# A change to a kernel

A Trainium2 kernel in raw Bass. Each change is traced through the code before it is run; then its result is given, and at the end why.

## The inputs

From the reference program:

~~~python
D_MODEL = 2048
BATCH = 1
SEQ = 256
DEPTH = 1
DEC_BATCH = 8
DEC_SEQ = 16
PAST_LEN = 128
CHUNK = 64
HEAD_DIM = 128
FOX_HEADS = 8
FOX_WIDTH = FOX_HEADS * HEAD_DIM
GDN_HEADS = 8
GDN_DK = 128
GDN_DV = 128
GDN_QK_WIDTH = GDN_HEADS * GDN_DK
GDN_V_WIDTH = GDN_HEADS * GDN_DV
GDN_CONV_CH = 2 * GDN_QK_WIDTH + GDN_V_WIDTH
CONV_W = 4
MIX_WIDTH = FOX_WIDTH + GDN_V_WIDTH
IN_SPLITS = (FOX_WIDTH, FOX_WIDTH, FOX_WIDTH, FOX_HEADS,
             GDN_QK_WIDTH, GDN_QK_WIDTH, GDN_V_WIDTH, GDN_HEADS, GDN_HEADS, GDN_V_WIDTH)
IN_COLS = sum(IN_SPLITS)
QBLK = 128
D_FF = ((8 * D_MODEL + 3 * 256 - 1) // (3 * 256)) * 256
DEEPNORM_ALPHA = (2 * DEPTH) ** 0.25
DEEPNORM_BETA = (8 * DEPTH) ** -0.25
FGATE_BIAS_MEAN = 2.0
DT_MIN = 0.001
DT_MAX = 0.1
LN_EPS = 1e-5
RMS_EPS = 1e-6
L2_EPS = 1e-6
kernel_name = 'hybrid_fox_gdn_streaming_encoder_step'
~~~

The reference program's inputs, by name, type and shape:

~~~text
x_prompt: float32 [1, 256, 2048]
x_sample: float32 [8, 16, 2048]
cache_fox_k: float32 [1, 8, 128, 8, 128]
cache_fox_v: float32 [1, 8, 128, 8, 128]
cache_fox_logf: float32 [1, 8, 128, 8]
state_gdn: float32 [1, 8, 8, 128, 128]
state_gdn_conv: float32 [1, 8, 3, 3072]
ln_in_g: float32 [2048]
ln_in_b: float32 [2048]
w_in: float32 [1, 2048, 7192]
fox_f_bias: float32 [1, 8]
fox_norm_w: float32 [1, 128]
gdn_conv_w: float32 [1, 4, 3072]
gdn_a_log: float32 [1, 8]
gdn_dt_bias: float32 [1, 8]
gdn_norm_w: float32 [1, 128]
w_out: float32 [1, 2048, 2048]
ln_mix_g: float32 [1, 2048]
ln_mix_b: float32 [1, 2048]
ffn_w_gate: float32 [1, 2048, 5632]
ffn_w_up: float32 [1, 2048, 5632]
ffn_w_down: float32 [1, 5632, 2048]
ln_ffn_g: float32 [1, 2048]
ln_ffn_b: float32 [1, 2048]
~~~

## The kernel

This version passes the check below. Parts that the changes do not touch are left out, as marked.

~~~python
from contextlib import ExitStack
import numpy as np
import concourse.bass as bass
from concourse import mybir
F32 = mybir.dt.float32
F32R = mybir.dt.float32r
I32 = mybir.dt.int32
ALU = mybir.AluOpType
ACT = mybir.ActivationFunctionType
AX = mybir.AxisListType.X
P = 128
D = 2048
TT = 3
TOK = TT * P
HEADS = 8
HD = 128
NB = 8
NQ = 16
# ... lines 19 to 27 left out
TAP = 4
# ... lines 29 to 72 left out
C_ID, C_ONE, C_LP, C_LS, C_UP, C_US = (P * n for n in range(6))
C_MP = 6 * P
C_MS = C_MP + 2 * P
C_LV = C_MS + 2 * P
# ... lines 77 to 93 stand in the diff
EARLY_TURN_AT = 8
OUT_STORE_AT = 26
GDN_KIND = (1, 0, 2)
LEVEL_AT = (0, 17, 20, 23, 27, 31, 34)
LEVELS_DONE = 37
# ... lines 99 to 125 left out
def encoder_layer(nc, x_prompt, x_sample, cache_k, cache_v, cache_logf, state_gdn, state_conv, ln_in_g, ln_in_b,
# ... lines 127 to 132 left out
    def sem(name):
        if name not in sems:
            sems[name] = top.enter_context(nc.semaphore(name))
        return sems[name]
# ... lines 137 to 142 left out
        return sem(next(name for name, steps in GATE_STEPS.items() if step in steps))
    def gate_count(step):
        return next(steps.index(step) + 1 for steps in GATE_STEPS.values() if step in steps)
    def pool_wait(pool, event, value):
        pool.wait_ge(event, value)
        pool.sem_inc(sem("pool_waited"), 1)
    def sb(ctx, name, shape, dt=F32):
        return ctx.enter_context(nc.sbuf_tensor(name, shape, dt))
    with top:
# ... lines 152 to 159 left out
        bank = [top.enter_context(nc.psum_tensor(f"bank{n}", [P, 512], F32)) for n in range(8)]
        ident, ones = cn[:, C_ID:C_ID + P], cn[:, C_ONE:C_ONE + P]
# ... lines 162 to 168 left out
        nwf = sb(top, "nwf", [P, 1])
# ... lines 170 to 172 left out
        def loads(sp, g, slot, parts, first=False):
# ... lines 174 to 199 left out
        def split_act(act, g0, n, i=0, per=0, width=CW):
# ... lines 201 to 204 left out
            nc.scalar.activation(w_hi[:, g % RING, 0:width], raw[:, g % RAW, 0:width], ACT.Copy).then_inc(sem("w_high"), 1)
        def split_dve(dve, g0, n, i=0, per=0, width=CW):
            g = g0 + n
            dve.wait_ge(sem("w_high"), g + per * i + 1)
            nc.vector.tensor_tensor(w_lo[:, g % RING, 0:width], raw[:, g % RAW, 0:width],
                                    w_hi[:, g % RING, 0:width], ALU.subtract).then_inc(sem("w_split"), 1)
        def keep_act(act, g, kept):
            act.wait_ge(sem(f"w_loaded{g % RAW}"), landed(g, 0, 0, 0))
            nc.scalar.activation(kept_hi[:, kept, :], raw[:, g % RAW, :], ACT.Copy).then_inc(sem("w_high"), 1)
# ... lines 214 to 258 left out
        def wait_acc(eng, name, block, t, g_end):
            if t < TT - 1:
                eng.wait_ge(sem(name + "_done"), (TT - 1) * block + t + 1)
            else:
                eng.wait_ge(sem("w_used"), g_end)
# ... lines 264 to 279 left out
        def link(dve, ins):
            chain[0] += 1
            ins.then_inc(sem("dve_chain"), 1)
# ... lines 283 to 327 left out
        def ln_val_act(act, norm, k, xt, gbc):
# ... lines 329 to 331 left out
            nc.scalar.activation(xt[:, k % 2, :], bank[6 + k % 2][:, 0:TOK], ACT.Identity,
                                 scale=gbc[:, 0, k:k + 1], bias=gbc[:, 1, k:k + 1]).then_inc(sem("n_val"), 1)
# ... lines 334 to 357 left out
        def early_val_act(act, t, xt, gbc):
            act.wait_ge(sem("n_ps"), KD + t + 1)
            for k in range(EARLY):
                nc.scalar.activation(xt[:, t, k * P:(k + 1) * P], EARLY_BANK[t][:, k * P:(k + 1) * P], ACT.Identity,
                                     scale=gbc[:, 0, k:k + 1], bias=gbc[:, 1, k:k + 1]).then_inc(sem("n_val"), 1)
# ... lines 363 to 370 left out
        def load_gb(eng, gb, g, b):
            eng.dma_start(gb[0], g.partition_broadcast(P)).then_inc(sem("gb_in"), 16)
            eng.dma_start(gb[1], b.partition_broadcast(P)).then_inc(sem("gb_in"), 16)
# ... lines 374 to 391 left out
        with mid:
            mixF_hi = sb(mid, "mixF_hi", [P, HEADS, TOK], F32R)
            mixF_lo = sb(mid, "mixF_lo", [P, HEADS, TOK], F32R)
            with ExitStack() as entry:
                gb0w = sb(entry, "gb0w", [P, 2, D])
            mixG_hi = sb(mid, "mixG_hi", [P, HEADS, TOK], F32R)
            mixG_lo = sb(mid, "mixG_lo", [P, HEADS, TOK], F32R)
# ... lines 399 to 413 left out
            nwg2 = sb(mid, "nwg2", [P, 1])
            gbuf = sb(mid, "gbuf", [P, TT, CW])
            with ExitStack() as ctx:
# ... lines 417 to 438 left out
                def start_pool(pool):
                    pool.dma_start(ident, const_in[:, C_ID:C_ID + P]).then_inc(sem("consts"), 16)
# ... lines 441 to 454 left out
                    pool.dma_start(nwf[:], fox_norm_w.rearrange("a p -> p a")).then_inc(sem("small"), 16)
# ... lines 456 to 503 left out
                def start_pe(pe):
                    def turns():
# ... lines 506 to 517 left out
                    nc.tensor.transpose(bank[5][:, 0:2 * KD], lnrows[:], ident[0:2 * KD, 0:2 * KD])\
                        .then_inc(sem("gb0_ps"), 1)
                    pe.wait_ge(sem("x_in2_0"), 16)
                    for _ in range(WARM_IN):
                        nc.tensor.matmul(bank[4][:, 0:P], ident, ident, start=True, stop=True)
                    ln_turn_pe(pe, 0, 0), ln_turn_pe(pe, 0, 1)
                    gemm(pe, G_FOX, NP_IN, aT_hi, aT_lo, 0, GATES, ACC, "acc", 0, first=True, between=Course(turns()),
                         ready=lambda n: pe.wait_ge(sem("n_low"), n + 1))
            b3, b4, b5, b6, b7 = bank[3:8]
# ... lines 527 to 532 stand in the diff
                return x.rearrange("p (a x) -> p a x", a=2)[:, :, 0:P].rearrange("p a (j x) -> p a j x", j=4)[:, :, :, 0:NQ]
            def of_parity(ps):
# ... lines 535 to 537 left out
            def per_token(x, h, n=TT):
                return x[:, 0:n, bass.ds(h, 1)].broadcast_to([P, n, HD])
            with ExitStack() as ctx:
# ... lines 541 to 543 left out
                qkT = work_a[:, NB * HD:NB * HD + 2 * TOK].rearrange("p (a c) -> p a c", a=2)
# ... lines 545 to 549 left out
                sc = sb(ctx, "sc", [P, TT, 2 * P])
                nmax = sb(ctx, "nmax", [P, TT])
                den = sb(ctx, "den", [P, TT])
# ... lines 553 to 558 stand in the diff
                gbias = sb(ctx, "gbias", [P, 24])
                alog = sb(ctx, "alog", [P, HEADS])
# ... lines 561 to 574 left out
                def gates_pe(pe):
# ... lines 576 to 580 left out
                    def sums(col, pairs):
                        for j, (l, r) in enumerate(pairs):
                            ins = nc.tensor.matmul(sums_ps[:, col:col + r.free_size()], l, r,
# ... lines 584 to 596 left out
                def gates_act(act):
# ... lines 598 to 600 left out
                    nc.scalar.activation(mag[:], mag[:], ACT.Exp, scale=-1.0).then_inc(gate_event("emag"), 1)
                    act.wait_ge(gate_event("emag"), gate_count("emag"))
                    nc.scalar.activation(mag[:], mag[:], ACT.Ln, bias=1.0).then_inc(gate_event("lnmag"), 1)
                def beta_act(act):
                    nc.scalar.activation(beta[:], gate[:, :, 16:24], ACT.Tanh, scale=0.5).then_inc(gate_event("tanhb"), 1)
# ... lines 606 to 654 left out
                def fox_pe(pe, h, first=False):
                    later = FIRST_LATER if first else 0
                    def W(name):
                        pe.wait_ge(sem(name), h + 1)
# ... lines 659 to 673 left out
                    if first:
# ... lines 675 to 680 left out
                        nc.tensor.transpose(b5[0:ROWS, 0:P], neg[:], ident).then_inc(sem("f_neg_ps"), 1)
# ... lines 682 to 699 left out
                    nc.tensor.transpose(b7[:, 0:P], sc[:, 2, 0:P], ident).then_inc(sem("f_pT_ps1"), 1)
# ... lines 701 to 703 left out
                    nc.tensor.matmul(b5[:, 0:P], pT[:, 0, :], v[:, 0, :], start=True, stop=True)
                    nc.tensor.matmul(b5[:, P:2 * P], pT[:, 1, :], v[:, 0, :], start=True, stop=False)
                    nc.tensor.matmul(b5[:, P:2 * P], pT[:, 2, :], v[:, 1, :], start=False, stop=True)
                    nc.tensor.matmul(b5[:, 2 * P:3 * P], pT[:, 3, :], v[:, 2, :], start=True, stop=False)
                    W("f_pT1")
                    pe.wait_ge(sem("vc_in"), 16 * (h + 1))
                    for a, j, c in pairs():
# ... lines 711 to 723 stand in the diff
                        act.wait_ge(sem(name), h + 1)
                    if first:
# ... lines 726 to 729 left out
                    nc.scalar.activation(qT, b3[:, 0:TOK], ACT.Copy, scale=SCALE)
                    act.wait_ge(sem("zeros"), 1)
                    nc.scalar.activation(by_parity(qm[:]), of_parity(b3[:, 2 * P:TOK]), ACT.Copy, scale=SCALE)\
                        .then_inc(sem("f_qT"), 1)
                    if first:
                        yield 6
                        beta_act(act)
                        yield 9
                        decays_act(act)
# ... lines 739 to 744 stand in the diff
                        last = nc.scalar.activation(sc[:, t, 0:w], sc[:, t, 0:w], ACT.Exp, bias=nmax[:, t:t + 1],
                                                    accum_out=den[:, t:t + 1])
                    last.then_inc(sem("f_p"), 1)
# ... lines 748 to 754 stand in the diff
                def fox_dve(dve, h, first=False):
                    later = FIRST_LATER if first else 0
                    def W(name):
                        dve.wait_ge(sem(name), h + 1)
                    own = [0]
                    def after(ins):
                        own[0] += 1
                        ins.then_inc(sem("f_own"), 1)
                        dve.wait_ge(sem("f_own"), F_OWN * h + own[0])
# ... lines 764 to 775 left out
                    nc.vector.tensor_copy(kT, b4[:, 0:TOK]).then_inc(sem("f_kT"), 1)
# ... lines 777 to 782 left out
                    if first:
# ... lines 784 to 792 left out
                        last.then_inc(sem("f_neg"), 1)
                        yield 12
# ... lines 795 to 800 stand in the diff
                    nc.vector.tensor_tensor(fb[:, 1:5, :], key_rows, tiles(cn[:, C_MP:C_MP + 4 * P], 4),
                                            ALU.add).then_inc(sem("f_fb"), 1)
                    yield 10 + later
                    W("f_sp_ps"), W("f_fb")
                    nc.vector.scalar_tensor_tensor(
                        out=sc[:, 1, :], in0=b3[:, 0:2 * P], scalar=cfox[:, 1, bass.ds(h, 1)],
                        in1=fb[:, 1:3, :].rearrange("p a c -> p (a c)"), op0=ALU.add, op1=ALU.add)
                    nc.vector.scalar_tensor_tensor(
                        out=sc[:, 0, 0:P], in0=b3[:, 2 * P:3 * P], scalar=cfox[:, 0, bass.ds(h, 1)],
# ... lines 810 to 835 left out
                    after(last)
                    for t in range(TT):
                        last = nc.vector.scalar_tensor_tensor(
                            out=sc[:, t, 0:HD], in0=fo[:, t, :], scalar=1.0, in1=fo[:, t, :], op0=ALU.mult,
                            op1=ALU.mult, accum_out=fss[:, t:t + 1])
                    after(last)
                    after(nc.vector.tensor_scalar(fss[:], fss[:], 1.0 / HD, 1e-6, ALU.mult, ALU.add))
                    yield 32 + later
# ... lines 844 to 851 stand in the diff
                        in1=mixF_hi[:, bass.ds(h, 1), :], op0=ALU.mult, op1=ALU.subtract).then_inc(sem("f_mix"), 1)
                    assert own[0] == F_OWN
                def first_evac(act, t):
                    wait_acc(act, "acc", 0, t, G_FOX + NP_IN)
                    nc.scalar.activation(fbuf[:, t, :], bank[t][:, 0:3 * HD], ACT.Copy)
                    nc.scalar.activation(gate[:, t, :], bank[t][:, 3 * HD:GATES], ACT.Copy).then_inc(sem("acc_free"), 1)
                def fox_evac(act, h, t):
                    wait_acc(act, "acc", h, t, G_FOX + NP_IN * (h + 1))
                    nc.scalar.activation(fbuf[:, t, :], bank[t][:, 0:3 * HD], ACT.Copy)\
                        .then_inc(sem("acc_free"), 1)
                def gdn_evac(act, h, t):
                    wait_acc(act, "acc", HEADS + h, t, G_GDN + NP_IN * (h + 1))
                    nc.scalar.activation(gbuf[:, t, :], bank[t][:, :], ACT.Copy).then_inc(sem("acc_free"), 1)
# ... lines 865 to 874 stand in the diff
                def fox_pool(pool):
                    def load_cache(dst, src, h, name):
                        pool.dma_start(dst[:], src[0, :, :, bass.ds(h, 1), :].rearrange("b t o d -> t b (o d)"))\
                            .then_inc(sem(name), 16)
                    def load_keys(h):
                        for j in range(HD // SQUARE):
                            pool.dma_start(
                                kc[SQUARE * j:SQUARE * (j + 1), :, :].rearrange("p b (i q) -> p b i q", q=SQUARE),
                                cache_k[0, :, :, bass.ds(h, 1), SQUARE * j:SQUARE * (j + 1)]
                                .rearrange("b (i p) o q -> p b i (o q)", p=SQUARE)).then_inc(sem("kc_in"), 16)
# ... lines 885 to 948 left out
            with ExitStack() as ctx:
                early = sb(ctx, "early", [P, 3 * SEG * (NQ + 3)])
                ext = early[:].rearrange("p (a s q) -> p a s q", a=3, s=SEG)
                A, B = (early[:, n * TOK:(n + 1) * TOK].rearrange("p (t c) -> p t c", t=TT) for n in range(2))
# ... lines 953 to 956 left out
                R, vn, nv = (work_a[:, (3 + n) * TOK:(4 + n) * TOK].rearrange("p (t c) -> p t c", t=TT)
# ... lines 958 to 961 left out
                go = dec
# ... lines 963 to 990 left out
                def tl(x, t, c=P):
                    return x[:, t * c:(t + 1) * c]
                def last_head(h):
                    return isinstance(h, int)
# ... lines 995 to 998 left out
                def turn_bank(h):
                    return b6 if last_head(h) else b3
                def gdn_pe(pe, h):
                    def W(name):
                        pe.wait_ge(sem(name), h + 1)
                    def L(name, n, per_head):
                        pe.wait_ge(sem(name), per_head * h + n)
                    yield 2
                    pe.wait_ge(sem("acc_free"), TT * (HEADS + h + 1))
                    for p, a in enumerate(GDN_KIND):
# ... lines 1009 to 1021 stand in the diff
                    for t in range(TT):
# ... lines 1023 to 1025 left out
                    L("g_cv", 2, 3)
                    for t in range(TT):
                        last = nc.tensor.transpose(tl(b5, t), tl(gqT, t), ident)
                    last.then_inc(sem("g_tok_ps"), 1)
                    for n in range(1, LEVELS):
# ... lines 1031 to 1042 left out
                        if 1 << n > SQUARE:
                            nc.tensor.transpose(tl(b5, 1), U[:, 0, :], ident).then_inc(sem("g_Ta_ps"), 1)
# ... lines 1045 to 1116 left out
                    nc.tensor.matmul(tl(b3, 1), qkdT[:, 1, :], vn[:, 1, :], start=True, stop=True)\
                        .then_inc(sem("g_o_ps"), 1)
                    nc.tensor.matmul(b4[:, 0:P], ke[:, 1, :], vn[:, 1, :], start=True, stop=True)\
                        .then_inc(sem("g_S2_ps"), 1)
                    if last_head(h):
                        W("g_S2_ps")
                    else:
# ... lines 1124 to 1134 stand in the diff
                    def L(name, n, per_head):
                        act.wait_ge(sem(name), per_head * h + n)
                    yield 2
                    for p, a in enumerate(GDN_KIND):
                        yield 2 + p
                        L("g_raw_ps", p + 1, 3)
                        nc.scalar.activation(ext[:, a, :, 3:], cvb[p][:, 0:TOK].rearrange("p (s q) -> p s q", q=NQ),
                                             ACT.Copy).then_inc(sem("g_ext"), 1)
                        nc.scalar.activation(cv[:, a, :], cvb[p][:, 0:TOK], ACT.Copy,
                                             scale=cw[:, bass.ds((TAP - 1) * 24 + a * 8 + h, 1)])\
# ... lines 1145 to 1162 left out
                    for t in range(TT):
                        last = nc.scalar.activation(ke[:, t, :], tl(b6, t), ACT.Copy, scale=eR[:, t, bass.ds(h, 1)])
                    last.then_inc(sem("g_ke"), 1)
                    for t in range(TT):
                        last = nc.scalar.activation(decT[:, t, :], tl(grow, t), ACT.Relu, bias=Gc[:, t, bass.ds(h, 1)])
                    last.then_inc(sem("g_fall"), 1)
# ... lines 1169 to 1174 stand in the diff
                    tanh(2)
                    yield LEVEL_AT[5]
                    L("g_tok_ps", 3, 3), L("g_nrs", ROOT_STEPS, ROOT_STEPS)
                    for t in range(TT):
                        last = nc.scalar.activation(nv[:, t, :], tl(b3, t), ACT.Copy, scale=nrs[:, t:t + 1])
# ... lines 1180 to 1182 left out
                    nc.scalar.activation(T[:, 0, :], tl(b5, 1), ACT.Copy).then_inc(sem("g_Ta"), 1)
                    W("g_Tb_ps")
                    nc.scalar.activation(T[:, 1, :], b7[:, 0:P], ACT.Copy).then_inc(sem("g_Tb"), 1)
                    def decays(streams):
                        for b in streams:
                            last = nc.scalar.activation(S[:, b, :], S[:, b, :], ACT.Copy,
                                                        scale=eL[:, 2 + b, bass.ds(h, 1)])
                        return last
                    yield LEVELS_DONE - 2
                    W("g_ks_ps")
                    decays(range(2))
                    nc.scalar.activation(zg[:], gbuf[:, :, 3 * HD:], ACT.Tanh, scale=0.5).then_inc(sem("g_thz"), 1)
                    yield LEVELS_DONE + 1
                    W("g_S1_ps")
                    nc.scalar.activation(S1[:], b4[:, 0:P], ACT.Copy).then_inc(sem("g_S1"), 1)
# ... lines 1198 to 1207 stand in the diff
                        dve.wait_ge(sem(name), h + 1)
                    def L(name, n, per_head):
                        dve.wait_ge(sem(name), per_head * h + n)
                    own = [0]
                    def after(ins):
                        own[0] += 1
                        ins.then_inc(sem("g_own"), 1)
                        L("g_own", own[0], G_OWN)
                    def col(x, t):
                        return x[:, t, bass.ds(h, 1)]
                    def conv(p, taps):
# ... lines 1219 to 1221 left out
                        for r in taps:
                            w = cw[:, bass.ds(r * 24 + a * 8 + h, 1)]
                            ins = V.scalar_tensor_tensor(out=out, in0=ext[:, a, :, r:r + NQ], scalar=w, in1=out,
                                                         op0=ALU.mult, op1=ALU.add)
                            if r < TAP - 2:
                                after(ins)
                            else:
                                ins.then_inc(sem("g_sum"), 1)
                    def silu(p):
                        a = GDN_KIND[p]
                        L("g_th", p + 1, 3)
                        V.scalar_tensor_tensor(out=cv[:, a, :], in0=cvb[p][:, 0:TOK], scalar=1.0, in1=cv[:, a, :],
                                               op0=ALU.add, op1=ALU.mult).then_inc(sem("g_cv"), 1)
                    yield 2
                    dve.wait_ge(sem("g_rows_in"), 16 * (h + 1))
                    for t in range(TT):
                        m = C_MP if t < 2 else C_MS
                        ins = V.scalar_tensor_tensor(out=dec[:, t, :], in0=tl(grow, t), scalar=col(Gc, t),
                                                     in1=cn[:, m + P:m + 2 * P], op0=ALU.add, op1=ALU.add)
                    ins.then_inc(sem("g_decin"), 1)
# ... lines 1242 to 1255 left out
                    for t in range(TT):
                        ins = V.scalar_tensor_tensor(out=A[:, t, :], in0=tl(b4, t), scalar=gkr[:, 0, t:t + 1],
                                                     in1=dec[:, t, :], op0=ALU.mult, op1=ALU.mult)
                    after(ins)
                    after(V.tensor_tensor(B, A, lv[0].unsqueeze(1).broadcast_to([P, TT, P]), ALU.mult))
                    V.tensor_tensor(T[:], ident.unsqueeze(1).broadcast_to([P, TT, P]), B, ALU.subtract)\
                        .then_inc(sem("g_T1"), 1)
                    W("g_T1")
                    V.transpose(U[:, 0, :], T[:, 0, :]).then_inc(sem("g_Ua"), 1)
# ... lines 1265 to 1270 stand in the diff
                        L("g_Zb_ps", n, LEVELS - 1)
                        V.tensor_tensor(Z[:, 1:m, :], tiles(b6[:, P:m * P], m - 1),
                                        lv[n].unsqueeze(1).broadcast_to([P, m - 1, P]), ALU.mult)\
# ... lines 1274 to 1277 left out
                        L("g_UZa_ps", n, LEVELS - 1), L("g_Ua", n, LEVELS)
                        V.tensor_tensor(U[:, 0, :], U[:, 0, :], tl(b5, 0), ALU.subtract).then_inc(sem("g_Ua"), 1)
# ... lines 1280 to 1282 left out
                        if 2 << n <= SQUARE:
                            m = n_tiles(n + 1)
                            L("g_Ua", n + 1, LEVELS)
                            V.transpose(T[:, 0, :], U[:, 0, :]).then_inc(sem("g_Ta"), 1)
                            L("g_Ub", n + 1, LEVELS)
                            V.transpose(T[:, 1:m, :], U[:, 1:m, :]).then_inc(sem("g_Tb"), 1)
# ... lines 1289 to 1294 left out
                        if n == 5:
                            W("g_qk_ps")
                            W("g_decTm")
                            V.tensor_tensor(qkdT[:], tiles(b4[:, P:4 * P]), decT[:], ALU.mult).then_inc(sem("g_qkdT"), 1)
# ... lines 1299 to 1305 left out
                            V.scalar_tensor_tensor(out=R[:, 2, :], in0=tl(b3, 1), scalar=gkp[:, 1:2],
                                                   in1=R[:, 2, :], op0=ALU.mult, op1=ALU.add).then_inc(sem("g_R2"), 1)
                            V.stream_shuffle(oq[:, 2, :], dec[:, 2, :], half_swap).then_inc(sem("g_oq2"), 1)
                    yield LEVELS_DONE
                    W("g_v2_ps")
                    V.tensor_copy(vn[:, 2, :], tl(b3, 0)).then_inc(sem("g_v2"), 1)
                    W("g_v0_ps")
                    V.tensor_copy(vn[:, 0, :], tl(b6, 0)).then_inc(sem("g_v0"), 1)
# ... lines 1314 to 1317 left out
                    V.tensor_scalar(oq[:, 1, :], b5[:, P:2 * P], col(eG, 1), None, ALU.mult).then_inc(sem("g_R1"), 1)
                    yield LEVELS_DONE + 4
                    W("g_v1_ps")
                    V.tensor_copy(vn[:, 1, :], tl(b6, 0)).then_inc(sem("g_v1"), 1)
# ... lines 1322 to 1333 left out
                    for t in range(TT):
                        ins = V.scalar_tensor_tensor(out=R[:, t, :], in0=go[:, t, :], scalar=1.0, in1=go[:, t, :],
                                                     op0=ALU.mult, op1=ALU.mult, accum_out=gss[:, t:t + 1])
                    after(ins)
                    after(V.scalar_tensor_tensor(out=gss[:], in0=gss[:], scalar=1.0 / HD, in1=floor[:], op0=ALU.mult,
                                                 op1=ALU.add))
                    rsqrt(grs[:], gss[:], pol[:], after)
                    L("g_zg", 2, 2)
# ... lines 1342 to 1348 stand in the diff
                        W("g_Ss_ps"), W("g_Sdec")
                    else:
                        W("g_Ss_ps"), W("g_Sdec")
                        prompt_state()
                    for j, (bk, c) in enumerate(stream_banks(h)):
# ... lines 1354 to 1364 stand in the diff
                def gdn_pool(pool, h):
                    G = nc.gpsimd
                    def W(name):
                        pool_wait(pool, sem(name), h + 1)
# ... lines 1369 to 1389 left out
                    pool_wait(pool, sem("g_cv"), 3 * h + 1)
# ... lines 1391 to 1394 left out
                    pool_wait(pool, sem("g_cv"), 3 * h + 2)
# ... lines 1396 to 1406 left out
                    def root(ins):
                        steps[0] += 1
                        ins.then_inc(sem("g_nrs"), 1)
                        pool_wait(pool, sem("g_nrs"), ROOT_STEPS * h + steps[0])
                    pool_wait(pool, sem("g_own"), G_OWN * h + G_NSS)
# ... lines 1412 to 1432 left out
                def load_state(eng, h):
                    eng.dma_start(S[:], state_gdn[0, :, bass.ds(h, 1)].rearrange("b o k v -> k b (o v)"))\
                        .then_inc(sem("g_S_in"), 16)
                def store_state(eng, h):
                    eng.wait_ge(sem("g_state"), h + 2)
                    eng.dma_start(o_sp[0, 0, bass.ds(h, 1)].rearrange("o k v -> (o k) v"), S1[:])\
                        .then_inc(sem("g_S_out"), 16)
# ... lines 1440 to 1450 stand in the diff
                    for n in range(RAW + A_DVE, NP_IN):
                        loads(sp, G_GDN + NP_IN + n, n % RAW, gdn_parts(1, n, n % RAW))
# ... lines 1453 to 1465 left out
                def gdn_stage_pool(pool):
# ... lines 1467 to 1469 left out
                    pool_wait(pool, sem("f_mix"), HEADS)
# ... lines 1471 to 1488 left out
                OUT_BANKS = (("acc", ACC, 2 * HEADS), ("accb", (b3, b4, b7), 0))
                def out_evac(dve, c, t):
                    name, banks, blk = OUT_BANKS[c % 2]
# ... lines 1492 to 1495 left out
                    xs = x_res[:, t, bass.ds(c * CW, CW)]
                    nc.vector.scalar_tensor_tensor(out=xs, in0=xs, scalar=ALPHA, in1=banks[t][:, :], op0=ALU.mult,
                                                   op1=ALU.add).then_inc(sem(name + "_free"), 1)
                def out_stats(dve, c, t):
                    name, banks, blk = OUT_BANKS[c % 2]
                    dve.wait_ge(sem(name + "_free"), TT * (blk + c // 2) + t + 1)
# ... lines 1502 to 1508 stand in the diff
                        nc.vector.tensor_scalar(eGm[:, a, :], eGs[:], parity[:, 1 - a:2 - a], None, ALU.mult)
# ... lines 1510 to 1527 left out
                def gdn_stage_pe(pe):
# ... lines 1529 to 1532 left out
                    def product(c, k, t):
                        n = OUT_AT[c, k]
                        g, kept = G_OUT + n, OUT_STREAM[n][2]
                        name, banks, blk = OUT_BANKS[c % 2]
                        hi, lo = (mixF_hi, mixF_lo) if k < HEADS else (mixG_hi, mixG_lo)
                        pe.wait_ge(sem("w_split"), g + 1)
                        if k == 0:
                            if c != 1:
                                pe.wait_ge(sem(name + "_free"), TT * (blk + c // 2 - 1) + t + 1)
                            elif t == 0:
                                pe.wait_ge(sem("g_own"), G_OWN * (HEADS - 1) + G_READ)
                            elif t == 1:
                                pe.wait_ge(sem("g_S1_new"), HEADS)
                            else:
                                pe.wait_ge(sem("g_state"), HEADS + 1)
                        if k >= HEADS:
                            pe.wait_ge(sem("g_mix"), k - HEADS + 2)
# ... lines 1550 to 1556 stand in the diff
                        elif t == TT - 1 and kept is None:
                            kept_next = n + 1 < NP_OUT and OUT_STREAM[n + 1][2] is not None
# ... lines 1559 to 1577 left out
        with ExitStack() as ctx:
# ... lines 1579 to 1703 left out
            def load_blocks(sp, i, m):
                sp.wait_ge(sem("h_stored"), 16 * (m + i) + 16)
                for r in range(4):
                    sp.dma_start(
                        hT_lo[SQUARE * r:SQUARE * (r + 1), bass.ds(4 * i, 4), :].bitcast(F32)
                        .rearrange("b k (a c) -> b k a c", c=SQUARE),
                        h_blocks.rearrange("(a b) (k r c) -> b k r a c", b=SQUARE, k=4, r=4)[:, :, r]).then_inc(sem("h_moved"), 16)
# ... lines 1711 to 1716 left out
            def moved_dve(dve, i, m):
                for t in range(TT):
                    yield MOVED_AT[t]
                    dve.wait_ge(sem("h_high"), TT * (m + i) + t + 1)
                    nc.vector.tensor_tensor(blocks_of(hT_lo, i, t), blocks_of(hT_lo, i, t).bitcast(F32),
                                            blocks_of(hT_hi, i, t), ALU.subtract).then_inc(sem("h_low"), 1)
# ... lines 1723 to 1730 left out
            def up_dve(dve, g0, j0, i):
# ... lines 1732 to 1747 left out
                dve.sem_inc(sem("acc2_free"), TT)
# ... lines 1749 to 1770 left out
            def dn1_product(pe, c, k, t):
# ... lines 1772 to 1774 left out
                name, banks, blk = down_banks(1, c)
# ... lines 1776 to 1790 left out
            def down_free(eng, half, c, t):
                name, _, blk = down_banks(half, c)
                eng.wait_ge(sem(name + "_free"), TT * (blk + (name == "acc2")) + t + 1)
            def down_evac(dve, half, c, t):
                name, banks, blk = down_banks(half, c)
# ... lines 1796 to 1859 left out
            def ffn_dve(dve):
                dve.sem_inc(sem("acc2_free"), TT)
# ... lines 1862 to 1891 left out
            def ffn_pe(pe):
# ... lines 1893 to 1904 left out
                for c in range(NCB):
                    name, banks, blk = down_banks(0, c)
# ... lines 1907 to 1919 left out
        with ExitStack() as ctx:
# ... lines 1921 to 1927 left out
            def centre(t, q):
                x, c = x_res[:, t, q * CW:(q + 1) * CW], slice(q * CW, (q + 1) * CW)
                nc.vector.scalar_tensor_tensor(out=x, in0=x, scalar=moments[:, t, 0:1], in1=gb_last[:, 0, c],
                                               op0=ALU.subtract, op1=ALU.mult).then_inc(sem("y_centred"), 1)
            def end_dve(dve):
                c = NCB - 1
                dve.wait_ge(sem("gb_in"), 64)
                for t in range(TT):
                    units = ((t, q) for q in range(QUARTERS))
                    def between_units(ins):
                        ins.then_inc(sem("dve_chain"), 1)
# ... lines 1939 to 2013 left out
~~~

## The check

Each version is built for the chip and then run in the instruction-level simulator with its race detector on. The run must end, and the outputs must be finite and agree with the reference within bounds. A version can fail by a data race, a semaphore race, a deadlock, NaN or inf, wrong values, a read of memory that it has not written, or a refusal by the build. The simulator fills memory that was never written with NaN and refuses most reads of bytes that still belong to an earlier tile.

## Change 1, to the kernel above

~~~diff
--- before.py
+++ after.py
@@ -77,17 +77,18 @@
 LEVELS = 7
 SQUARE = 32
 SAMPLE_LEVELS = 4
-F_OWN = 14
+F_OWN = 15
 ROWS = 2 * 3 * 8 + 8 * 8
 FIRST_LATER = 5
 FIRST_TURN_LATER = 2
 WARM_IN = 20
-G_OWN = 25
+G_OWN = 26
 G_READ = 15
 G_NSS = 5
 ROOT_STEPS = 12
 STORE_AT = 12
 MOVE_AT = (12, 15)
+TURN_STORE_AT, TURN_LOAD_AT, TURN_MIX_AT = 9, 11, 8
 MOVED_AT = (29, 35, 41)
 X_WHOLE_AT, X_WHOLE_STEP = 20, 6
 EARLY = 4
@@ -527,6 +528,18 @@
             def tiles(ap, n=TT):
                 return ap.rearrange("p (t c) -> p t c", t=n)
             rows = nc.dram_tensor("rows", (ROWS * P,), F32, kind="Internal").ap()
+            turns = nc.dram_tensor("turns", (TOK, HD), F32, kind="Internal").ap()
+            def turned_by_pe(h):
+                return isinstance(h, int) and h == HEADS - 1
+            def store_turned(sp, tile, ready, count):
+                sp.wait_ge(sem(ready), count)
+                sp.dma_start(turns.rearrange("(t p) f -> p t f", p=P), tile).then_inc(sem("o_stored"), 16)
+            def load_moved(sp, tile, h):
+                sp.wait_ge(sem("o_stored"), 16 * (h + 1))
+                for r in range(4):
+                    sp.dma_start(
+                        tile[SQUARE * r:SQUARE * (r + 1), :].rearrange("b (a c) -> b a c", c=SQUARE),
+                        turns.rearrange("(a b) (r c) -> b r a c", b=SQUARE, r=4)[:, r]).then_inc(sem("o_moved"), 16)
             def row_of(r, n=1):
                 return rows[bass.ds(r * P, n * P)]
             def by_parity(x):
@@ -553,6 +566,8 @@
                 rden = sb(ctx, "rden", [P, TT])
                 pT = sb(ctx, "pT", [P, 4, P])
                 fo = sb(ctx, "fo", [P, TT, HD])
+                fturn = sc[:].rearrange("p t c -> p (t c)")[:, 0:TOK]
+                fmoved = pT[:].rearrange("p t c -> p (t c)")[:, 0:TOK]
                 fss = sb(ctx, "fss", [P, TT])
                 frs = sb(ctx, "frs", [P, TT])
                 qT, kT = qkT[:, 0, :], qkT[:, 1, :]
@@ -711,13 +726,14 @@
                         last = nc.tensor.matmul(b5[c, 2 * P:3 * P], pm[:, a * P + 32 * j:a * P + 32 * j + 32],
                                                 vc[:, 2 * j + a, :], start=False, stop=(a == 1))
                     last.then_inc(sem("f_o_ps"), 1)
-                    yield 41 + min(later, FIRST_TURN_LATER)
-                    W("f_o")
-                    for t in range(TT):
-                        last = nc.tensor.transpose(b3[:, t * P:(t + 1) * P], fo[:, t, :], ident)
-                    last.then_inc(sem("f_oT_ps"), 1)
-                    yield 45 + later
-                    W("f_mix")
+                    if turned_by_pe(h):
+                        yield 41
+                        W("f_o")
+                        for t in range(TT):
+                            last = nc.tensor.transpose(b3[:, t * P:(t + 1) * P], fo[:, t, :], ident)
+                        last.then_inc(sem("f_oT_ps"), 1)
+                        yield 45
+                        W("f_mix")
                 def fox_act(act, h, first=False):
                     later = FIRST_LATER if first else 0
                     def W(name):
@@ -739,6 +755,11 @@
                         yield 13
                         act.wait_ge(sem("f_neg_ps"), 1)
                         nc.scalar.activation(negT[0:ROWS, :], b5[0:ROWS, 0:P], ACT.Copy).then_inc(sem("f_neg"), 1)
+                    else:
+                        yield TURN_MIX_AT
+                        act.wait_ge(sem("o_moved"), 64 * h)
+                        nc.scalar.activation(mixF_hi[:, bass.ds(h - 1, 1), :], fmoved.unsqueeze(1), ACT.Copy,
+                                             scale=nwf[:]).then_inc(sem("f_mix_hi"), 1)
                     yield 16 + later
                     W("f_max")
                     for t, w in ((0, P), (1, 2 * P), (2, 2 * P)):
@@ -748,7 +769,9 @@
                     yield 24 + later
                     W("f_pT_ps0")
                     nc.scalar.activation(pT[:, 0:4, :], tiles(b6[:, :], 4), ACT.Copy).then_inc(sem("f_pT0"), 1)
-                    yield 41 + min(later, FIRST_TURN_LATER)
+                    if not turned_by_pe(h):
+                        return
+                    yield 41
                     W("f_oT_ps")
                     nc.scalar.activation(mixF_hi[:, bass.ds(h, 1), :], b3[:, 0:TOK].unsqueeze(1), ACT.Copy, scale=nwf[:])\
                         .then_inc(sem("f_mix_hi"), 1)
@@ -795,6 +818,11 @@
                         W("f_row_ps")
                         key_rows = tiles(b7[:, :], 4)
                     else:
+                        dve.wait_ge(sem("f_mix_hi"), h)
+                        nc.vector.scalar_tensor_tensor(
+                            out=mixF_lo[:, bass.ds(h - 1, 1), :], in0=fmoved.unsqueeze(1), scalar=nwf[:],
+                            in1=mixF_hi[:, bass.ds(h - 1, 1), :], op0=ALU.mult, op1=ALU.subtract)\
+                            .then_inc(sem("f_mix"), 1)
                         dve.wait_ge(sem("f_rows_in"), 160 * h)
                         key_rows = frow
                     nc.vector.tensor_tensor(fb[:, 0, :], key_rows[:, 0, :], cn[:, C_MP + P:C_MP + 2 * P], ALU.add)
@@ -844,8 +872,15 @@
                     rsqrt(frs[:], fss[:], pol[:], after)
                     for t in range(TT):
                         last = nc.vector.tensor_scalar(fo[:, t, :], fo[:, t, :], frs[:, t:t + 1], None, ALU.mult)
+                    if not turned_by_pe(h):
+                        after(last)
+                        nc.vector.transpose(fturn, fo[:].rearrange("p t c -> p (t c)"))\
+                            .then_inc(sem("f_o"), 1)
+                        assert own[0] == F_OWN
+                        return
+                    own[0] += 1
                     last.then_inc(sem("f_o"), 1)
-                    yield 41 + min(later, FIRST_TURN_LATER)
+                    yield 41
                     W("f_mix_hi")
                     nc.vector.scalar_tensor_tensor(
                         out=mixF_lo[:, bass.ds(h, 1), :], in0=b3[:, 0:TOK].unsqueeze(1), scalar=nwf[:],
@@ -865,10 +900,17 @@
                 def fox_sp(sp):
                     for n in range(RAW + A_DVE, NP_IN):
                         loads(sp, NP_IN + n, n % RAW, fox_parts(1, n, n % RAW))
+                    def next_turn(n, h):
+                        if n == TURN_STORE_AT:
+                            store_turned(sp, fturn.rearrange("p (t c) -> p t c", t=TT), "f_o", h + 1)
+                        if n == TURN_LOAD_AT:
+                            load_moved(sp, fmoved, h)
                     with sp.Fori(0, HEADS - 2) as i:
                         for n in range(NP_IN):
+                            next_turn(n, i)
                             loads(sp, 2 * NP_IN + n + NP_IN * i, n % RAW, fox_parts(i + 2, n, n % RAW))
                     for n in range(NP_IN):
+                        next_turn(n, HEADS - 2)
                         loads(sp, G_GDN + n, n % RAW, gdn_parts(0, n, n % RAW))
                     for n in range(RAW + A_DVE):
                         loads(sp, G_GDN + NP_IN + n, n % RAW, gdn_parts(1, n, n % RAW))
@@ -1009,13 +1051,11 @@
                         yield 2 + p
                         if p == 0:
                             W("g_state")
-                        if p == 2:
-                            W("g_mix")
                         for t in range(TT):
                             last = nc.tensor.transpose(tl(cvb[p], t), gbuf[:, t, a * HD:(a + 1) * HD], ident)
                         last.then_inc(sem("g_raw_ps"), 1)
                     yield 9
-                    L("g_cv", 1, 3), W("g_mix")
+                    L("g_cv", 1, 3)
                     for t in range(TT):
                         last = nc.tensor.transpose(tl(b6, t), tl(gkT, t), ident)
                     last.then_inc(sem("g_tok_ps"), 1)
@@ -1124,11 +1164,12 @@
                         W("g_vm")
                         streams(0), streams(1)
                     streams(2), streams(3).then_inc(sem("g_Ss_ps"), 1)
-                    yield LEVELS_DONE + 10
-                    W("g_o")
-                    for t in range(TT):
-                        last = nc.tensor.transpose(tl(turn_bank(h), t), go[:, t, :], ident)
-                    last.then_inc(sem("g_oT_ps"), 1)
+                    if last_head(h):
+                        yield LEVELS_DONE + 10
+                        W("g_o")
+                        for t in range(TT):
+                            last = nc.tensor.transpose(tl(turn_bank(h), t), go[:, t, :], ident)
+                        last.then_inc(sem("g_oT_ps"), 1)
                 def gdn_act(act, h):
                     def W(name):
                         act.wait_ge(sem(name), h + 1)
@@ -1169,6 +1210,10 @@
                     yield 12
                     W("g_fall")
                     nc.scalar.activation(decT[:], decT[:], ACT.Exp, scale=-1.0).then_inc(sem("g_decT"), 1)
+                    yield 14
+                    act.wait_ge(sem("o_moved"), 64 * (HEADS - 1 + h))
+                    nc.scalar.activation(mixG_hi[:, bass.ds(h, 1), :], vn.rearrange("p t c -> p (t c)").unsqueeze(1),
+                                         ACT.Copy, scale=nwg2[:]).then_inc(sem("g_mix_hi"), 1)
                     yield 16
                     squares(1, b5, qkdT)
                     yield LEVEL_AT[4]
@@ -1198,10 +1243,11 @@
                     decays(range(2, 5))
                     yield LEVELS_DONE + 4
                     decays(range(5, NB)).then_inc(sem("g_Sdec"), 1)
-                    yield 48
-                    W("g_oT_ps")
-                    nc.scalar.activation(mixG_hi[:, bass.ds(h, 1), :], turn_bank(h)[:, 0:TOK].unsqueeze(1), ACT.Copy,
-                                         scale=nwg2[:]).then_inc(sem("g_mix_hi"), 1)
+                    if last_head(h):
+                        yield 48
+                        W("g_oT_ps")
+                        nc.scalar.activation(mixG_hi[:, bass.ds((h + 1) % HEADS, 1), :], turn_bank(h)[:, 0:TOK].unsqueeze(1),
+                                             ACT.Copy, scale=nwg2[:]).then_inc(sem("g_mix_hi"), 1)
                 def gdn_dve(dve, h):
                     V = nc.vector
                     def W(name):
@@ -1265,6 +1311,12 @@
                     V.transpose(U[:, 1:3, :], T[:, 1:3, :]).then_inc(sem("g_Ub"), 1)
                     for n in range(1, LEVELS):
                         yield LEVEL_AT[n] - (SLOTS if n == 1 else 0)
+                        if n == 1:
+                            W("g_mix_hi")
+                            V.scalar_tensor_tensor(out=mixG_lo[:, bass.ds(h, 1), :],
+                                                   in0=vn.rearrange("p t c -> p (t c)").unsqueeze(1), scalar=nwg2[:],
+                                                   in1=mixG_hi[:, bass.ds(h, 1), :], op0=ALU.mult,
+                                                   op1=ALU.subtract).then_inc(sem("g_mix"), 1)
                         m = n_tiles(n)
                         L("g_Za_ps", n, LEVELS - 1)
                         V.tensor_tensor(Z[:, 0, :], tl(b4, 0), lv[n], ALU.mult).then_inc(sem("g_Za"), 1)
@@ -1342,7 +1394,13 @@
                     for t in range(TT):
                         ins = V.scalar_tensor_tensor(out=go[:, t, :], in0=go[:, t, :], scalar=grs[:, t:t + 1],
                                                      in1=zg[:, t, :], op0=ALU.mult, op1=ALU.mult)
-                    ins.then_inc(sem("g_o"), 1)
+                    if last_head(h):
+                        own[0] += 1
+                        ins.then_inc(sem("g_o"), 1)
+                    else:
+                        after(ins)
+                        V.transpose(R.rearrange("p t c -> p (t c)"), go[:].rearrange("p t c -> p (t c)"))\
+                            .then_inc(sem("g_o"), 1)
                     yield LEVELS_DONE + 8
                     if last_head(h):
                         yield LEVELS_DONE + 11
@@ -1354,11 +1412,13 @@
                         part = S[:, 2 * j:2 * j + 2, :].rearrange("p w c -> p (w c)")
                         ins = V.tensor_tensor(part, part, bk[:, c:c + 2 * P], ALU.add)
                     ins.then_inc(sem("g_state"), 1)
-                    yield 48
-                    W("g_mix_hi")
-                    V.scalar_tensor_tensor(out=mixG_lo[:, bass.ds(h, 1), :], in0=turn_bank(h)[:, 0:TOK].unsqueeze(1),
-                                           scalar=nwg2[:], in1=mixG_hi[:, bass.ds(h, 1), :], op0=ALU.mult,
-                                           op1=ALU.subtract).then_inc(sem("g_mix"), 1)
+                    if last_head(h):
+                        yield 48
+                        dve.wait_ge(sem("g_mix_hi"), h + 2)
+                        V.scalar_tensor_tensor(out=mixG_lo[:, bass.ds((h + 1) % HEADS, 1), :],
+                                               in0=turn_bank(h)[:, 0:TOK].unsqueeze(1), scalar=nwg2[:],
+                                               in1=mixG_hi[:, bass.ds((h + 1) % HEADS, 1), :], op0=ALU.mult,
+                                               op1=ALU.subtract).then_inc(sem("g_mix"), 1)
                     assert own[0] == G_OWN
                 def load_decay_rows(pool, h):
                     pool.dma_start(grow[:], row_of(3 * h, 3).partition_broadcast(P)).then_inc(sem("g_rows_in"), 16)
@@ -1440,11 +1500,14 @@
                     eng.dma_start(o_ss[0, :, bass.ds(h, 1)].rearrange("b o k v -> k b (o v)"), S[:])\
                         .then_inc(sem("g_S_out"), 16)
                 def next_state(eng, n, h):
+                    if n == STORE_AT - 1:
+                        store_turned(eng, R, "g_o", h + 1)
                     if n == STORE_AT:
                         store_state(eng, h)
                     if n == STORE_AT + 2:
                         eng.wait_ge(sem("g_S_out"), 32 * (h + 1))
                         load_state(eng, h + 1)
+                        load_moved(eng, vn.rearrange("p t c -> p (t c)"), HEADS - 1 + h)
                 def gdn_sp(sp):
                     sp.wait_ge(sem("f_kcT1"), HEADS)
                     load_state(sp, 0)
@@ -1502,7 +1565,6 @@
                     return row_stats(t, c)
                 def gdn_stage_dve(dve):
                     dve.sem_inc(sem("g_state"), 1)
-                    dve.sem_inc(sem("g_mix"), 1)
                     dve.wait_ge(sem("f_o_ps"), HEADS)
                     link(dve, nc.vector.stream_shuffle(eGs[:], eG[:, 2, :], half_swap))
                     for a in range(2):
@@ -1550,7 +1612,8 @@
                         high, less = (w_hi[:, g % RING, :], w_lo[:, g % RING, :]) if kept is None else \
                             (kept_hi[:, OUT_KEPT_AT + kept, :], kept_lo[:, OUT_KEPT_AT + kept, :])
                         for j, (l, r) in enumerate(((hi, high), (hi, less), (lo, high))):
-                            last = nc.tensor.matmul(banks[t][:, :], l[:, k % HEADS, t * P:(t + 1) * P], r,
+                            last = nc.tensor.matmul(banks[t][:, :], l[:, k if k < HEADS else (k + 1) % HEADS,
+                                                                      t * P:(t + 1) * P], r,
                                                     start=(k == 0 and j == 0), stop=(k == NP_IN - 1 and j == 2))
                         if k == NP_IN - 1 and (t < TT - 1 or c == NCB - 1):
                             last.then_inc(sem(name + "_done"), 1)
~~~

### Trace

1. Hunks in order.
- Constants: F_OWN 14 to 15, G_OWN 25 to 26, new TURN_STORE_AT/TURN_LOAD_AT/TURN_MIX_AT = 9, 11, 8.
- New DRAM `turns` [384, 128]; `turned_by_pe`, `store_turned` (sem `o_stored`), `load_moved` (four DMAs, sem `o_moved`).
- `fturn` views 384 of 768 columns of `sc`; `fmoved` views 384 of 512 columns of `pT`.
- `fox_pe`: the transposes into b3, with `f_oT_ps` and `W("f_mix")`, only where `turned_by_pe(h)`.
- `fox_act`: for non-first heads a mix of head h-1 from `fmoved` (`f_mix_hi`); the old b3 mix only for the PE-turned head.
- `fox_dve`: deferred `mixF_lo` of h-1 (`f_mix`); the end either transposes into `fturn` or keeps the old path.
- `fox_sp`: `next_turn` at n = 9 and 11.
- `gdn_pe`: `g_mix` waits removed; turn transposes (`g_oT_ps`) only for the last head.
- `gdn_act`, `gdn_dve`: mix of h-1 from `vn` into mixG slot h; last head also into slot (h+1)%8; `R` takes the transpose.
- `next_state`: store of `R` at n = 11, load into `vn` at n = 14.
- The initial `g_mix` increment is removed; product indices of mixG are rotated by one.

2. Constants. In `fox_dve` a non-last head adds one `after(last)`, 15 in all. The turned head does `own[0] += 1` without an increment of `f_own`, which is the last fox head, so no later head counts on it. GDN is built the same way, 26. Both asserts hold.

3. Is the block move a real transpose? The Trainium skill's Vector page says that the DVE transpose works on independent 32x32 blocks. So `fturn[32B+b, 32K+c] = fo[32B+c, 32K+b]`. The store puts token block a = 4t+B at rows 32a+b. The load gives `tile[32r+b, 32a+c] = turns[32a+b, 32r+c]`, which is fo at token 32a+c, feature 32r+b. That is the full transpose. Each of the four SBUF destinations steps partitions in dim 0 only, over 32 of them. Legal.

4. Reuse of `sc`. Head h+1 writes `sc[:, 1, :]` on DVE at slot 10. Before it stands `dve.wait_ge(sem("f_mix_hi"), h)`, ACT waited `o_moved` 64*h, and the SP load waited `o_stored` 16*(h+1). For h = 0: store reaches 16, load reaches 64, head 1 waits 64. For head 6: 112 and 448, and head 7 waits 448. Every wait is for the full sum, so early engine completions cannot meet it. The store has read `sc` by then.

5. Reuse of `pT`. Its head-h matmul readers finish before `f_o_ps`, then `fo`, then `f_o`, then the load. The next write, ACT at slot 24, waits `f_pT_ps0`, behind `f_max`, behind the DVE mix. Ordered. `turns` is rewritten only after the next `f_o`, also behind these.

6. Does SP block a load that ACT needs? SP waits for `f_o` of head i at n = 9 of the pieces for product i+2, while head i runs beside product i+1, whose loads are already issued. ACT then waits at slot 8 until SP has issued n up to 10, so the lookahead of RAW plus the split distance must cover about eight pieces. RAW and A_DVE are left out; this stays open. In GDN, slot 14 against n = 14 asks the same.

7. Fox semaphore counts. `f_mix_hi`: heads 1 to 7 raise it to 7 by the deferred mix, then head 7's own makes 8, and `W("f_mix_hi")` asks 8. `f_mix`: 7 deferred plus 1 gives 8; PE's `W("f_mix")` and Pool's `HEADS` ask 8. Both agree.

8. `f_oT_ps`. The increment is now inside `if turned_by_pe(h):`:
`last.then_inc(sem("f_oT_ps"), 1)`
`turned_by_pe` is true only for the int HEADS - 1, so there is one increment in the kernel, value 1. Before, each head gave one, hence 8 at head 7. The reader in `fox_act` is still `W("f_oT_ps")`, and its W is `act.wait_ge(sem(name), h + 1)`. With h = 7 it asks 8. Does anything else raise it? No other printed line does, and no hunk adds a compensating `sem_inc`; in the version that passed, heads 0 to 6 supplied the seven now missing. ACT waits at 1 >= 8 for ever.

9. What follows. ACT never makes its own `f_mix_hi`, which stays at 7. DVE `W("f_mix_hi")` asks 8 and stops, so `f_mix` stays at 7; PE's `W("f_mix")` asks 8 and Pool asks HEADS. All four stop. The driver that passes head 7 is left out. If it were no int there, the PE branch would never run, and step 10 would still decide.

10. `g_oT_ps`. PE raises it only under `if last_head(h):`, once. ACT under `if last_head(h):` calls `W("g_oT_ps")`, which asks h + 1. The last GDN head is 7, so 8 is asked of a semaphore that reaches 1. This is a second hang of the same kind.

11. GDN mix counts. Head h's deferred mix brings `g_mix_hi` and `g_mix` to h+1; the last head adds a ninth. `dve.wait_ge(sem("g_mix_hi"), h + 2)` asks 9. The product asks `k - HEADS + 2`: k = 8 asks 2, head 0 in slot 1; k = 15 asks 9, head 7 in slot 0. The indices agree and the removed initial increment is right.

12. GDN head 0 reads `vn` with `o_moved` 448 already met, so it mixes leftover `work_a` bytes into slot 0. The last head overwrites slot 0 before use. `vn` covers columns 1536 to 1920 of `work_a`; `qkT` writes 1024 to 1792. Who writes 1792 to 1920 is in lines left out, so a NaN read there is possible and undecided.

13. GDN reuse. The load into `vn` stands behind `g_S_out`, behind `g_state` h+2, behind `g_Ss_ps`, which PE issues after its last `vn` matmul. The Trainium skill's TensorE page says that matmuls complete in program order, so `vn` is free. Removed `W("g_mix")`: b3 is no longer read by a mix in looped heads, and `W("g_state")` covers the rest. At GDN head 0, PE's own `W("f_mix")` guards b3.

14. Weighing. The transpose route, buffer reuse and mix counts hold. The one fault that is certain on every schedule is the once-incremented `f_oT_ps` against a wait for 8 at fox head 7, repeated in `g_oT_ps`. It precedes GDN head 0's slot-14 read of `vn`. The lookahead in step 6 could only hang earlier, which is the same kind. The forecast is a deadlock, with ACT waiting on `f_oT_ps`.

Verdict before the run: it deadlocks (chance of passing: 3 in 100).

### Result

The version deadlocked.

~~~text
DeadlockException: Deadlock detected!
simulate(): machine quiescent with 22 timeline(s) still parked — deadlock:
  core 0 I-2149: parked on SemWait { wait: SyncWait { sync_type: semaphore, id: 148, ant_name: Some("f_mix"), wait_mode: sem_ge_imm, wait_value: Some(8), wait_reg: None }, receive_overhead_ns: 8 }
  core 0 I-2957: parked on SemWait { wait: SyncWait { sync_type: semaphore, id: 185, ant_name: Some("f_oT_ps"), wait_mode: sem_ge_imm, wait_value: Some(8), wait_reg: None }, receive_overhead_ns: 8 }
  core 0 I-492: parked on SemWait { wait: SyncWait { sync_type: semaphore, id: 113, ant_name: Some("w_split"), wait_mode: sem_ge_imm, wait_value: Some(145), wait_reg: None }, receive_overhead_ns: 0 }
  core 0 I-5268: parked on SemWait { wait: SyncWait { sync_type: semaphore, id: 184, ant_name: Some("f_mix_hi"), wait_mode: sem_ge_imm, wait_value: Some(8), wait_reg: None }, receive_overhead_ns: 7 }
  core 0 I-8401: parked on SemWait { wait: SyncWait { sync_type: semaphore, id: 148, ant_name: Some("f_mix"), wait_mode: sem_ge_imm, wait_value: Some(8), wait_reg: None }, receive_overhead_ns: 29 }
[cut]
~~~

## Trying a fix

Step 8 found this fault: the wait on `f_oT_ps` in the message asks 8, but only one increment remains. Step 9 accounts for `f_mix_hi` and `f_mix` at 8. Step 10 gives the twin, `g_oT_ps`, mended here too. Both waits must ask 1.

~~~diff
--- before.py
+++ after.py
@@ -773,5 +773,5 @@
                         return
                     yield 41
-                    W("f_oT_ps")
+                    act.wait_ge(sem("f_oT_ps"), 1)
                     nc.scalar.activation(mixF_hi[:, bass.ds(h, 1), :], b3[:, 0:TOK].unsqueeze(1), ACT.Copy, scale=nwf[:])\
                         .then_inc(sem("f_mix_hi"), 1)
@@ -1246,5 +1246,5 @@
                     if last_head(h):
                         yield 48
-                        W("g_oT_ps")
+                        act.wait_ge(sem("g_oT_ps"), 1)
                         nc.scalar.activation(mixG_hi[:, bass.ds((h + 1) % HEADS, 1), :], turn_bank(h)[:, 0:TOK].unsqueeze(1),
                                              ACT.Copy, scale=nwg2[:]).then_inc(sem("g_mix_hi"), 1)
~~~

Each semaphore is raised once, on the last of the three transposes, so a wait for 1 still orders ACT after all of them. Fox head 7 then raises `f_mix_hi` and `f_mix` to 8. What the first hang hid is the GDN stage: the slot-14 wait against the load at n = 14, and the read of `vn` at head 0, whose last 128 columns depend on left-out writers. These are the main risks. Chance of passing: 79 in 100.

The patched version failed with a data race.

~~~text
RaceCondition: Single-core race (core 0)
WRITE(dec) without proper synchronization with prior op READ(dec) which is DVE instruction #628, but this WRITE is only synchronized with DVE instructions through #627.
Prior Instruction I-5716 : DVE StreamTranspose wait:S[g_own]>=R[DVE_tmp_5713] out=[dt.float32@work_a_set+1152:[[2304, 128], [1, 384]]] in=[dt.float32@dec_set:[[384, 128], [1, 384]]]  update:S[g_o]++1
Current Instruction I-5294 : DVE TensorScalarPtr out=[dt.float32@dec_set:[[384, 128], [1, 128]]] in=[dt.float32@work_b_set+1536:[[2048, 128], [1, 128]], dt.float32@Gc_set:R[DVE_tmp_5297][[24, 128], [1, 1]], dt.float32@cn_set+896:[[2184, 128], [1, 128]]] op0=AluOpType.add reverse0=False op1=AluOpType.add reverse1=False apply_transpose=False is_tensor_scalar_addr=False is_scalar_tensor_tensor=True is_tensor_tensor_scan=False negate_second_output=False 
~~~

### A second try, on top of the first

The deadlock is gone; a race that it hid now shows. `go = dec`, so for a head that is not last the new `V.transpose(R..., go...)` reads `dec`: the prior instruction, DVE #628, which raises `g_o`. The next head's first `scalar_tensor_tensor` writes `dec[:, t, :]`, synchronised only through #627, the `go` product that `after(ins)` covers. In the kernel before the change the reader was PE, and DVE's wait for `g_mix_hi`, behind `g_oT_ps`, came before the next head. The deferred wait for `g_mix_hi` now stands at n == 1, after this write. DVE has to wait for the previous transpose itself: `g_o` at h when head h starts, as earlier heads have made h increments. Fox's later `fo` writes stand behind `f_mix_hi` and `f_o`, so no twin is printed there.

~~~diff
--- before.py
+++ after.py
@@ -1281,4 +1281,5 @@
                     yield 2
                     dve.wait_ge(sem("g_rows_in"), 16 * (h + 1))
+                    dve.wait_ge(sem("g_o"), h)
                     for t in range(TT):
                         m = C_MP if t < 2 else C_MS
~~~

Head 0 asks 0, head 7 asks 7, and each earlier head raises `g_o` once in DVE's own queue before the wait, so it cannot hang and it puts the transpose before every new write of `dec`. The new wait leaves all counts alone. What remains is another reuse in the second GDN head, such as an early write of `R` in left-out lines before its store is known to be done, or the SP lookahead. Chance of passing: 76 in 100.

The patched version passed the check.

The patched version passed, so both counts agree and the race on `dec` is closed; it was not run on a chip. The patch cures both faults. The waits for 1 still put ACT behind all three transposes, and the wait for `g_o` orders the `dec` writes behind the transpose that reads `dec`. The turn by store and load is kept. The two lines of the first try were not tested apart; the `g_o` wait is the only difference between the run with the race and the run that passed.

## Why change 1 failed

Two rules decide the case. The first comes from the code: a wait for `h + 1` needs `h + 1` increments in all, here one from each head. In the kernel before the change every head incremented, so `h + 1` matched. A chip would hang too: no instruction can bring `f_oT_ps` to 8.

The second comes from the race message: under this check a write on DVE needs a wait or an explicit drain that covers the last read of the same bytes, even where that read is on DVE as well. No run shows wrong values from this race. Counting the product before the transpose does not cover the transpose. Before the change `go` was read by PE, and the chain from `g_oT_ps` through `g_mix_hi` to DVE closed each head.

The trace in hindsight. Step 8 decided the first run, with step 9's chain behind it. Step 10's second fault is real by the code, though no run stopped on it.

Step 9 is false in "step 10 would still decide". With a non-int head 7, both ACT and DVE would return early, `f_mix` would stay at 7, and Pool's `pool_wait(pool, sem("f_mix"), HEADS)` would already stop. The wait value 8 fits h = 7.

Step 6 rested on left-out lookahead. ACT reached head 7's wait in the first run, which settles it for the fox loop; the patched version settles it for GDN. Step 12's NaN doubt rested on left-out lines; the patched version met no such failure.

Step 14's claim that buffer reuse holds was wider than steps 4, 5 and 13 had checked: none of them treats `dec`, which `go` shares. The second run failed there, so the trace missed a fault that its forecast of a deadlock hid.

To carry over. When an increment made once per head is moved under a condition that holds only for the last head, recount every wait on that semaphore, above all those hidden in a helper that asks for `h + 1`. Then ask which buffer reuse the removed chain had ordered, also where reader and writer now share an engine.
